# A change to a kernel

A Trainium2 kernel in Tile. Each change is traced through the code before it is run; then its result is given, and at the end why.

## The inputs

From the reference program:

~~~python
D_MODEL = 1024
BATCH = 1
SEQ = 256
DEPTH = 2
GRID_W = 64
CTX_LEN = 256
NORM_EPS = 1e-6
FFN_DIM = 4 * D_MODEL
HEAD_DIM = 64
RWKV_DIM = D_MODEL // 2
RWKV_HEADS = RWKV_DIM // HEAD_DIM
DECAY_LORA = 64
AAA_LORA = 64
GATE_LORA = 128
RWKV_COLS = 3 * RWKV_DIM + DECAY_LORA + AAA_LORA + GATE_LORA
RWKV_GN_EPS = 64e-5
DIFF_V = 2 * HEAD_DIM
DIFF_HEADS = (D_MODEL // 2) // DIFF_V
DIFF_QK = DIFF_HEADS * 2 * HEAD_DIM
DIFF_COLS = 2 * DIFF_QK + DIFF_HEADS * DIFF_V
HYB_IN = RWKV_COLS + DIFF_COLS
MIX_WIDTH = RWKV_DIM + DIFF_HEADS * DIFF_V
Q_BLOCK = 128
ROPE_BASE = 10000.0
ROPE_AXIS = HEAD_DIM // 2
D_INNER = 2 * D_MODEL
SSD_HEAD_DIM = 64
SSD_HEADS = D_INNER // SSD_HEAD_DIM
SSD_GROUPS = 8
SSD_HPG = SSD_HEADS // SSD_GROUPS
D_STATE = 128
CONV_W = 5
CONV_DIM = D_INNER + 2 * SSD_GROUPS * D_STATE
SSD_IN = D_INNER + CONV_DIM + SSD_HEADS
CHUNK = 128
N_EVEN = (DEPTH + 1) // 2
N_ODD = DEPTH // 2
kernel_name = "hybrid_rwkv7_diffattn_ssd_dit"
~~~

The reference program's inputs, by name, type and shape:

~~~text
x: float32 [1, 256, 1024]
c: float32 [1, 1024]
ctx: float32 [1, 256, 1024]
c_ctx: float32 [1024]
ada_w: float32 [2, 1024, 6144]
ada_b: float32 [2, 6144]
norm1_g: float32 [2, 1024]
norm2_g: float32 [2, 1024]
mlp_w1: float32 [2, 1024, 4096]
mlp_w2: float32 [2, 4096, 1024]
hy_w_in: float32 [1, 1024, 3328]
hy_w_out: float32 [1, 1024, 1024]
rwkv_mu: float32 [1, 1792]
rwkv_w0: float32 [1, 2, 512]
rwkv_w_up: float32 [1, 2, 64, 512]
rwkv_a0: float32 [1, 2, 512]
rwkv_a_up: float32 [1, 2, 64, 512]
rwkv_g_up: float32 [1, 128, 512]
rwkv_k_k: float32 [1, 512]
rwkv_k_a: float32 [1, 512]
rwkv_r_k: float32 [1, 8, 64]
rwkv_ln_w: float32 [1, 512]
rwkv_ln_b: float32 [1, 512]
diff_lq1: float32 [1, 64]
diff_lk1: float32 [1, 64]
diff_lq2: float32 [1, 64]
diff_lk2: float32 [1, 64]
diff_subln_g: float32 [1, 128]
ssd_w_in: float32 [1, 1024, 6176]
ssd_conv_w: float32 [1, 5, 4096]
ssd_conv_b: float32 [1, 4096]
ssd_dt_bias: float32 [1, 2, 32]
ssd_a_log: float32 [1, 2, 32]
ssd_d: float32 [1, 32]
ssd_norm_g: float32 [1, 2048]
ssd_w_out: float32 [1, 2048, 1024]
norm_f_g: float32 [1024]
~~~

## The kernel

This version passes the check below. Parts that the changes do not touch are left out, as marked.

~~~python
from contextlib import ExitStack
from itertools import chain, islice
import concourse.bass as bass
import concourse.tile as tile
from concourse import mybir
F32 = mybir.dt.float32
F32R = mybir.dt.float32r
I32 = mybir.dt.int32
AF = mybir.ActivationFunctionType
ALU = mybir.AluOpType
AX = mybir.AxisListType
PSUM = bass.MemoryType.PSUM
DRAM = bass.MemoryType.DRAM
ADD, SUB, MUL, MIN, MAX = ALU.add, ALU.subtract, ALU.mult, ALU.min, ALU.max
D = 1024
T = 256
NT = 512
EPS = 1e-6
GN_EPS = 64e-5
LAM0 = 0.8 - 0.6
NEG_E = -0.6065306597126334
PK = {}
# ... lines 23 to 30 left out
NPK = _o
def _cols(spec):
    d, o = {}, 0
    for n, w in spec:
        d[n] = (o, w)
        o += w
    return d, o
CT, NCT = _cols((("id", 128), ("ones", 128), ("bones", 128), ("mf", 128), ("mb", 128), ("cm", 256)))
CA, NCA = _cols((("perm", 128), ("cos", 256), ("sin", 256)))
CS, NCS = _cols((("trif", 128), ("trib", 128), ("strf", 128), ("strb", 128)))
def build(ctx: ExitStack, tc, xT, cT, pk_d, ct_d, ca_d, cs_d, lora_d, gup_d, cb_d, ada_w, adaT, w_in, w_out, w1, w2,
# ... lines 42 to 44 left out
    def dump(name, ap):
        if dbg is not None and name in dbg:
            nc.sync.dma_start(out=dbg[name], in_=ap)
    const = ctx.enter_context(tc.tile_pool(name="const", bufs=1))
    main = ctx.enter_context(tc.tile_pool(name="main", bufs=1))
    gen = ctx.enter_context(tc.tile_pool(name="gen", bufs=2))
    cm = ExitStack()
    mid = cm.enter_context(tc.tile_pool(name="mid", bufs=1, side="right"))
    dram = ctx.enter_context(tc.tile_pool(name="dram", bufs=1, space=DRAM))
    def ps_pools(stack, *bufs, names=("mm", "g", "ch")):
        for n, b in zip(names, bufs):
            PS[n] = stack.enter_context(tc.tile_pool(name=f"ps_{n}", bufs=b, space=PSUM, reuse_waits="tile"))
    PS = {}
    def mm(o, l, r, start=True, stop=True):
        pe.matmul(o, lhsT=l, rhs=r, start=start, stop=stop)
    def tt(o, a, b, op):
        dve.tensor_tensor(o, a, b, op)
    def ts(o, a, s1, op0, s2=None, op1=None):
        if op1 is None:
            dve.tensor_scalar(o, a, s1, None, op0)
        else:
            dve.tensor_scalar(o, a, s1, s2, op0, op1)
    def stt(o, a, s, b, op0, op1):
        dve.scalar_tensor_tensor(o, a, s, b, op0, op1)
    def actf(o, i, f, scale=1.0, bias=0.0, **kw):
        act.activation(out=o, in_=i, func=f, scale=scale, bias=bias, **kw)
    def psm(shape, name="mm"):
        return PS["mm"].tile(shape, F32, name=name, tag="mm")
    def psg(shape, name="g"):
        return PS["g"].tile(shape, F32, name=name, tag="g")
    def psc(shape, name="ch"):
        return PS["ch"].tile(shape, F32, name=name, tag="ch")
    pk = const.tile([128, NPK], F32, name="pk")
    nc.sync.dma_start(out=pk, in_=pk_d)
    ct = const.tile([128, 256], F32, name="ct")
    nc.sync.dma_start(out=ct, in_=ct_d[:, 0:256])
    def PV(n):
        o, w = PK[n]
        return pk[:, o:o + w]
    ident, ones = ct[:, 0:128], ct[:, 128:256]
    def rsqrt(x, scale, eps, n, tag):
        y, xh, t = (gen.tile([128, n], F32, name="nw_" + k, tag=tag + k) for k in "yxt")
# ... lines 87 to 100 left out
    def w_raw_tile(shape):
        return wpool.tile(shape, F32, name="wraw", tag="raw", bufs=3)
    def w_raw(view, shape, q=nc.sync):
        r = w_raw_tile(shape)
        q.dma_start(out=r, in_=view)
        return r
    def w_split(raw, shape, eng=dve, cp=False):
        h = wpool.tile(shape, F32R, name="wh", tag="wh", bufs=3)
        l = wpool.tile(shape, F32R, name="wl", tag="wl", bufs=3)
        if cp:
            pool.tensor_copy(h, raw)
        else:
            actf(h, raw, AF.Copy)
        eng.tensor_tensor(l, raw, h.bitcast(F32), SUB)
        return h, l
    def kview(w):
        return w.rearrange("(p j) n -> p j n", j=8)
    def fview(w):
        return w.rearrange("(j p) n -> p j n", p=128)
    def w_tiles(view, c0, n, eng=dve, npool=0, ncp=0):
        for b in range(0, n, 128):
            w = min(128, n - b)
            yield w_split(w_raw(view[:, :, c0 + b:c0 + b + w], [128, 8, w]), [128, 8, w],
                          pool if b < 128 * npool else eng, b < 128 * ncp)
    def gemm(ps, wt, rh, rl, n0, n1, k0=0, start=True, stop=True):
        h, l = wt
        for k in range(8):
            st, sp = start and k == 0, stop and k == 7
            mm(ps, h[:, k], rh[:, k0 + k, n0:n1], st, False)
            mm(ps, h[:, k], rl[:, k0 + k, n0:n1], False, False)
            mm(ps, l[:, k], rh[:, k0 + k, n0:n1], False, sp)
    csil = const.tile([128, 8, 32], F32, name="csil")
    cth = const.tile([128, 16], F32, name="cth")
# ... lines 134 to 137 left out
    mods = [const.tile([128, 6, 2, 8], F32, name=f"mods{l}") for l in range(2)]
    def ada(jobs, alloc, w, ahead=3, q=None):
        tiles = [(l, m, j, c) for l, m in jobs for j in range(8) for c in range(0, D, w)]
        raws = []
        n = w // 8
        def load():
            if tiles:
                l, m, j, c = tiles.pop(0)
                r = alloc([128, w], "araw")
                (nc.sync if q is None else q).dma_start(
                    out=r, in_=ada_w.rearrange("(p j) n -> p j n", j=8)[:, j, m * D + c:m * D + c + w])
                raws.append(r)
        for _ in range(ahead):
            load()
        for l, m in jobs:
# ... lines 153 to 161 left out
            row = gen.tile([128, 2, 128], F32, name="adarow", tag="adarow", bufs=1)
# ... lines 163 to 169 left out
    def ada_rows(jobs, p, bufs, ahead, q, W):
        cb = p.tile([128, 2, D], F32, name="cb")
# ... lines 172 to 180 left out
        tiles = [(l * 6 + m - 5, j, c) for l, m, _ in jobs for j in range(8) for c in range(0, D, W)]
        raws = []
        def load():
            if tiles:
                m, j, c = tiles.pop(0)
                raws.append(p.tile([128, W], F32, name="arow", tag="arow", bufs=bufs))
                q.dma_start(out=raws[-1], in_=adaT[m][:, j, c:c + W])
# ... lines 188 to 190 left out
        for l, m, ns in jobs:
            sums = gen.tile([128, 2, 8, n], F32, name="asum", tag="asum", bufs=1)
# ... lines 193 to 203 left out
            b = PK["adab"][0] + 48 * l + m * 8
            tt(o, sums[:, 0:ns, :, 0], pk[:, b:b + 8].unsqueeze(1).to_broadcast([128, ns, 8]), ADD)
    def run(*gs):
        while True:
            for g, n in gs:
                for _ in range(n):
                    if next(g, g) is g and g is gs[0][0]:
                        return
    def norm_acc(p, n):
        return [p.tile([128, T], F32, name=f"acc{n}"), None, 0]
    def norm_add(acc, x):
        a, _, n = acc
        acc[2] += 1
        if n == 0:
            actf(a, x, AF.Square)
        else:
            sq = gen.tile([128, T], F32, name="sq", tag="sq" if n < 7 else "nap", bufs=2)
            actf(sq, x, AF.Square)
            if n < 7:
                tt(a, a, sq, ADD)
            else:
                acc[1] = sq
    def norm_rstd(acc):
        ps = psg([128, 2], "nps")
        for i, a in enumerate(acc[0:2]):
            for q in range(2):
                mm(ps[:, q:q + 1], a[:, q * 128:q * 128 + 128], ones[:, 0:1], i == 0 and q == 0, i == 1 and q == 1)
        r = rsqrt(ps, 1.0 / D, EPS, 2, "nr")
        pb = psg([128, T], "npb")
        for q in range(2):
            mm(pb[:, q * 128:q * 128 + 128], r[:, q:q + 1].to_broadcast([128, 128]), ident)
        return pb
    def norm(x, accs, l, gname, m_sh, m_sc, hh, hl, ss, eng=dve):
        g = PV(gname)[:, l * 8:l * 8 + 8]
        pbs, gs = {}, {}
        for s in ss:
            pbs[s] = norm_rstd(accs[s])
            gs[s] = gen.tile([128, 8], F32, name="gs", tag="gs", bufs=2)
            stt(gs[s], mods[l][:, m_sc, s], 1.0, g, ADD, MUL)
        for j in range(8):
            yield
            for s in ss:
                c = slice(s * T, s * T + T)
                t = gen.tile([128, T], F32, name="nap", tag="nap", bufs=2)
# ... lines 248 to 251 left out
    def halloc():
        hh = main.tile([128, 8, NT], F32R, name="hh", tag="hh")
        hl = main.tile([128, 8, NT], F32R, name="hl", tag="hl")
        return hh, hl
    def residual(ps, x, l, m, j, accs=None, dst=None, ss=None):
        dst = dst or x
        for i, s in enumerate(ss or range(len(x))):
            stt(dst[s][:, j], ps[:, i * T:i * T + T], mods[l][:, m, s, j:j + 1], x[s][:, j], MUL, ADD)
            if accs is not None:
                norm_add(accs[s], dst[s][:, j])
    E2 = [slice(0, 64), slice(64, 128)]
    Q = lambda d, b: slice(64 * d + 32 * b, 64 * d + 32 * b + 32)
    with ExitStack() as c1:
# ... lines 265 to 267 left out
        reg = c1.enter_context(tc.tile_pool(name="reg", bufs=1))
        cr = reg.tile([128, NCT - 256], F32, name="cr")
        def CV(n):
            o, w = CT[n]
            return cr[:, o - 256:o - 256 + w]
        def r4(shape, name):
            return reg.tile(shape, F32, name=name, tag="r4", bufs=6)
        wv = kview(w_in)
        todo, ready = [], []
        def w_unit():
            w_ahead(3)
            return ready.pop(0)
        def w_ahead(n):
            while todo and len(ready) < n:
                v, c, k, eng = todo.pop(0)
                r, h, l = (reg.tile([128, 4, 128], dt, name=nm, tag=nm, bufs=b)
                           for nm, dt, b in (("rw", F32, 3), ("rh", F32R, 3), ("rl", F32R, 3)))
                nc.sync.dma_start(out=r, in_=v[:, k:k + 4, c:c + 128])
                actf(h, r, AF.Copy)
                eng.tensor_tensor(l, r, h.bitcast(F32), SUB)
                ready.append((h, l))
        def unit(ps, ah, al, k0, start, stop, c=slice(0, NT), wt=None):
            h, l = wt or w_unit()
            for k in range(4):
                mm(ps, h[:, k], ah[:, k0 + k, c], start and k == 0, False)
                mm(ps, h[:, k], al[:, k0 + k, c], False, False)
                mm(ps, l[:, k], ah[:, k0 + k, c], False, stop and k == 3)
        def in_half(ps, i):
            unit(ps, hh, hl, 4 * i, i == 0, i == 1)
        def enqueue(v, cols, ks=(0, 4), engs=(pool,)):
            todo.extend((v, c, k, engs[i % len(engs)]) for i, c in enumerate(cols) for k in ks)
        for k in (0, 4):
            enqueue(wv, [1536, 512], (k,), (dve,))
        enqueue(wv, [0, 1024], (0, 4), (dve,))
        for hp in range(1, 4):
            enqueue(wv, [512 + 128 * hp, 128 * hp, 1024 + 128 * hp], (0, 4), (dve,))
        enqueue(wv, [1664], (0, 4), (dve,))
        for hd in range(4):
            enqueue(wv, [1792 + 512 * i + 128 * hd for i in range(3)])
        def split(src, hi, lo):
            actf(hi, src, AF.Copy)
            tt(lo, src, hi.bitcast(F32), SUB)
        with tc.tile_pool(name="x0", bufs=1) as xp:
            x0 = [xp.tile([128, 8, T], F32, name=f"x0{s}") for s in range(2)]
# ... lines 312 to 314 left out
            araw = lambda sh, n: r4(sh, n) if next(i) % 3 else xp.tile(sh, F32, name=n, tag="araw", bufs=3)
# ... lines 316 to 319 left out
            for s in range(2):
# ... lines 321 to 326 left out
                gs[s] = gen.tile([128, 8], F32, name="gs", tag="gs", bufs=2)
                stt(gs[s], mods[0][:, 1, s], 1.0, PV("n1")[:, 0:8], ADD, MUL)
            for j in range(8):
                for s in range(2):
                    c = slice(s * T, s * T + T)
                    t = gen.tile([128, T], F32, name="nap", tag="nap", bufs=2)
# ... lines 333 to 339 left out
        mixd = dram.tile([128, 8, NT], F32, name="mixd")
        bond = [dram.tile([128, 4, T], F32, name=f"bond{i}") for i in range(2)]
        gated = dram.tile([128, 4, NT], F32, name="gated")
        vtd = dram.tile([NT, 512], F32, name="vtd")
        ard = dram.tile([128, 2, 4, 512], F32, name="ard")
        bkd = dram.tile([128, 4, 1024], F32, name="bkd")
        scr = [[dram.tile([128, 1024], F32, name=f"{n}scr{i}") for n in "LZY"] for i in range(2)]
        def ar_tile(p, name):
            return p.tile([128, 2, 4, 4, 2, 64], F32, name="AR", tag=name)
        def bk_tile(p, name):
            return p.tile([128, 4, 4, 4, 64], F32, name="BK", tag=name)
        R1, R0 = dict(AR=ar_tile(mid, "ar"), BK=bk_tile(mid, "bk")), {}
        for i, R in enumerate((R0, R1)):
            R["PC"] = reg.tile([128, 2, 4, 4], F32, name=f"PC{i}")
            R["TT"] = reg.tile([128, 4, 8, 64], F32, name=f"TT{i}")
        def rwkv_T(R, s, eng):
            L_, Z_, Y_ = scr[s]
            TT = R["TT"]
# ... lines 358 to 365 left out
            Z = r4([128, 32, 32], "Z")
            zf = Z.rearrange("p a b -> p (a b)")
            pool.memset(zf, 0.0)
            pool.memset(zf[:, 0:1024:33], 1.0)
            yield
            for q in range(31):
                n, m = 31 - q, q + 1
                tb = reg.tile([128, 256], F32, name="tb", tag="tb", bufs=1)
                t3 = tb[:, 0:n * m].rearrange("p (a b) -> p a b", b=m)
                eng.tensor_tensor(t3, Lp[:, q, q + 1:32].unsqueeze(2).to_broadcast([128, n, m]),
                                  Z[:, q, 0:m].unsqueeze(1).to_broadcast([128, n, m]), MUL)
                eng.tensor_tensor(Z[:, q + 1:32, 0:m], Z[:, q + 1:32, 0:m], t3, SUB)
                yield
# ... lines 379 to 382 left out
            ZX = r4([128, 4, 8, 32], "ZX")
# ... lines 384 to 400 left out
            for c2 in range(2):
# ... lines 402 to 409 left out
                actf(TT[Q(1, 1), c_, :, 0:32], xp_[Q(1, 1)], AF.Copy, scale=-1.0)
                pool.memset(TT[Q(0, 1), c_, :, 0:32], 0.0)
                pool.memset(TT[Q(1, 0), c_, :, 32:64], 0.0)
            yield
        nc.sync.dma_start(out=cr, in_=ct_d[:, 256:NCT])
        ca = reg.tile([128, NCA], F32, name="ca")
        nc.sync.dma_start(out=ca, in_=ca_d)
        with tc.tile_pool(name="prep", bufs=1) as pp:
            def ring(name, shape, bufs):
                return pp.tile(shape, F32, name=name, tag=name, bufs=bufs)
            lora = pp.tile([128, 1024], F32, name="lora")
            nc.sync.dma_start(out=lora, in_=lora_d)
            gup = pp.tile([128, 512], F32, name="gup")
            nc.sync.dma_start(out=gup, in_=gup_d)
            sm = pp.tile([128, 60], F32, name="sm")
# ... lines 425 to 434 left out
            wda = pp.tile([128, NT], F32, name="wda")
            sg = pp.tile([128, NT], F32, name="sg")
            e1s = [pp.tile([128, 2, 4, 66], F32, name=f"e1{i}") for i in range(2)]
            for e in e1s:
                e = e.rearrange("p d c t -> p (d c) t")
                pool.memset(e[:, :, 0:1], 1.0)
                pool.memset(e[:, :, 65:66], 1.0)
            rot = [0]
            def bank():
                rot[0] += 1
                return PS["x"].tile([128, NT], F32, name="inps", tag="x") if rot[0] % 3 == 0 else psm([128, NT], "inps")
            def shiftmix(n, o, ps=None):
                if ps is None:
                    ps = bank()
                    in_half(ps, 0)
                    yield
                    in_half(ps, 1)
                p3 = lambda a: a.rearrange("p (s t) -> p s t", s=2)
                actf(o, ps, AF.Identity, scale=mu1[:, n:n + 1])
                for i, j in ((slice(0, T - 1), slice(1, T)), (slice(1, T), slice(0, T - 1))):
                    stt(p3(o)[:, :, j], p3(ps)[:, :, i], muh[:, n:n + 1], p3(o)[:, :, j], MUL, ADD)
            def kk_norm(hp, k):
# ... lines 457 to 464 left out
                for q in range(4):
                    for e in range(2):
                        mm(kb[E2[e], q * 128:q * 128 + 128], rn[:, 2 * q + e:2 * q + e + 1].to_broadcast([128, 64]),
                           ident)
                kk2 = ring("kk2", [128, NT], 2)
# ... lines 470 to 472 left out
            def v_tok(hp, v):
                vp = psg([128, 4, 128], "vp")
                for q in range(4):
                    pe.transpose(vp[:, q], v[:, q * 128:q * 128 + 128], ident)
                vt = ring("vtk", [128, 4, 128], 2)
                actf(vt, vp, AF.Copy)
                nc.scalar.dma_start(
                    out=vtd.rearrange("(q p) c -> p q c", p=128)[:, :, hp * 128:hp * 128 + 128], in_=vt)
            def stream(hp, s, krv):
                R = (R0, R1)[s]
                cs_ = slice(s * T, s * T + T)
                k_ = krv[0][:, cs_]
                bd = lambda a: a.unsqueeze(1).to_broadcast([128, 2, T])
                cd = lambda a: a.rearrange("p d (c t) -> p d c t", t=64)
                c3 = lambda a: a.rearrange("p (c t) -> p c t", t=64)
                if s == 1:
                    AR, BK = R["AR"][:, :, hp], R["BK"][:, hp]
                else:
                    AR, BK = r4([128, 2, 4, 2, 64], "ARs"), r4([128, 4, 4, 64], "BKs")
# ... lines 492 to 505 left out
                for d in range(2):
                    sl = slice(None, None, 1 - 2 * d)
                    dve.tensor_tensor_scan(cs[:, d, sl], CV("cm"), lw[:, d, sl], 0.0, MUL, ADD)
                e1 = e1s[s]
                actf(e1[:, :, :, 1:65], cd(cs), AF.Exp)
                e2 = cs
                actf(e2, cs, AF.Exp, scale=-1.0)
# ... lines 513 to 521 left out
                for d in range(2):
                    stt(AR[:, d, :, 0], c3(kk2), 2.0, e1[:, d, :, 2 * d:2 * d + 64], MUL, MUL)
                for e in range(2):
                    ps = psc([128, 4, 64], "Lps")
                    for c in range(4):
                        for d in range(2):
                            l, r = BK[E2[e], c, 3 * d], AR[E2[e], d, c, 0]
                            mm(ps[E2[d], c], *((l, r) if d == 0 else (r, l)))
                    actf(R["TT"][:, :, 2 * hp + e], ps, AF.Copy)
                yield
                r_, v_ = krv[1][:, cs_], krv[2][:, cs_]
                pool.tensor_tensor(ka, cd(km_), cd(e2), MUL)
                for d in range(2):
                    pool.tensor_tensor(AR[:, d, :, 1], c3(r_), e1[:, d, :, 1:65], MUL)
                    ce = 1 + 63 * (1 - d)
                    actf(R["PC"][:, d, :, hp], e1[:, d, :, ce], AF.Copy)
                if s == 0:
                    nc.gpsimd.dma_start(out=ard[:, :, hp], in_=AR.rearrange("p d c i t -> p d (c i t)"))
                    nc.gpsimd.dma_start(out=bkd[:, hp], in_=BK.rearrange("p c i t -> p (c i t)"))
                bsum = gen.tile([128, T], F32, name="bsum", tag="sq", bufs=2)
                pool.tensor_tensor(bsum, km_[:, 0], km_[:, 1], ADD)
                stt(bsum, bsum, rkh[:, hp:hp + 1], r_, MUL, MUL)
                bp = psg([128, T], "bp")
                mm(bp, CV("bones"), bsum)
                bo = reg.tile([128, T], F32, name="bo", tag="bo", bufs=2)
                tt(bo, v_, bp, MUL)
                nc.sync.dma_start(out=bond[s][:, hp], in_=bo)
            def gate(hp):
                gp = psg([128, NT], "gt")
                mm(gp, gup[:, hp * 128:hp * 128 + 128], sg)
                gs_ = ring("smq", [128, NT], 2)
                actf(gs_, gp, AF.Copy)
                nc.scalar.dma_start(out=gated[:, hp], in_=gs_)
# ... lines 555 to 578 left out
            krvs, kks, early = [], [], []
            T1, T0 = rwkv_T(R1, 1, dve), rwkv_T(R0, 0, dve)
            after = {}
            step = lambda g, n=1: lambda: [next(g, None) for _ in range(n)]
            for hp in range(4):
                K = (lambda hp: (yield from kk_norm(hp, krvs[hp][0])))(hp)
# ... lines 585 to 593 left out
            A = ada([(0, m) for m in range(2, 5)], lambda sh, n: ring("arow", sh, 3), D, 2)
# ... lines 595 to 605 left out
        at = c1.enter_context(tc.tile_pool(name="at", bufs=1, reuse_waits="tile"))
        S = at.tile([128, 2, 4, 2, 64], F32, name="S")
        pool.memset(S.rearrange("p d h e v -> p (d h e v)"), 0.0)
        def rwkv_pre(R, s, st, G):
            chs = (st, 3 - st)
            G["tok"] = r4([128, 2, 4, 128], "tok")
            UV = G["UV"] = at.tile([128, 2, 8, 64], F32, name="UV", tag="UV", bufs=2)
            for d in range(2):
                c = chs[d]
                bk = lambda q, hp: R["BK"][q, hp, c, 2 * d:2 * d + 2].rearrange("p a t -> p (a t)")
                t0 = s * T + 64 * c
                nc.scalar.dma_start(out=UV[E2[1 - d], d], in_=vtd[t0:t0 + 64].rearrange("t (h v) -> t h v", h=8))
                G[d] = r4([128, 2, 4, 128], "GM")
                m_ = CV(("mf", "mb")[d]).unsqueeze(1).to_broadcast([128, 4, 128])
                gps = [(psc if s else psg)([128, 4, 128], "gp") for _ in range(2)]
                for hp in range(4):
                    for e in range(2):
                        mm(gps[e][:, hp], bk(E2[e], hp), R["AR"][E2[e], d, hp, c].rearrange("p a t -> p (a t)"))
                for e in range(2):
                    tt(G[d][:, e], gps[e], m_, MUL)
                    yield
                tk = (psc if s else psg)([128, 4, 128], "tk")
                for hp in range(4):
                    pe.transpose(tk[:, hp], bk(slice(0, 128), hp), ident)
                actf(G["tok"][:, d], tk, AF.Copy)
                yield
        def rwkv_step(R, st, G, s):
            chs = (st, 3 - st)
            UV = G["UV"]
            first = s == 1 and st == 0
            ar = lambda d, hp, i: R["AR"][:, d, hp, chs[d], i]
            sv = lambda d, hp: S[:, d, hp].rearrange("p e v -> p (e v)")
            rp = psc([128, 8, 64], "rp")
            for h in range(8):
                for d in range(2):
                    q = E2[1 - d]
                    mm(rp[E2[d], h], G[d][q, h % 2, h // 2, 0:64], UV[q, d, h], h == 0, first and h == 7)
            if not first:
                for hp in range(4):
                    for d in range(2):
                        mm(rp[E2[d], 2 * hp:2 * hp + 2].rearrange("p e v -> p (e v)"), ar(d, hp, 0), sv(d, hp),
                           False, hp == 3)
            r_ = at.tile([128, 8, 64], F32, name="r_", tag="r_")
            actf(r_, rp, AF.Copy)
            yp = psc([128, 8, 64], "yp")
            if not first:
                for hp in range(4):
                    for d in range(2):
                        mm(yp[E2[chs[d] // 2], 2 * hp:2 * hp + 2].rearrange("p e v -> p (e v)"), ar(d, hp, 1),
                           sv(d, hp), hp == 0, False)
            yield
            up = psc([128, 8, 64], "up")
            for h in range(8):
                for d in range(2):
                    mm(up[E2[d], h], R["TT"][E2[d], chs[d], h], r_[E2[d], h])
            actf(UV[E2[0], 0], up[E2[0]], AF.Copy, scale=-1.0)
            actf(UV[E2[1], 1], up[E2[1]], AF.Copy, scale=-1.0)
            yield
            if st < 3 or s == 1:
                sp = psc([128, 2, 4, 64], "sp")
                for d in range(2):
                    for h in range(8):
                        e = h % 2
                        mm(sp[E2[e], d, h // 2], G["tok"][:, d, h // 2, 64 * e:64 * e + 64], UV[:, d, h])
                for e in range(2):
                    q = E2[e]
                    Sd = S[q, :, :, e]
                    tt(Sd, sp[q], Sd, ADD)
                    for d in range(2):
                        pc = R["PC"][q, d, chs[d]].unsqueeze(2).to_broadcast([64, 4, 64])
                        tt(Sd[:, d], Sd[:, d], pc, MUL)
            yield
            for h in range(8):
                for d in range(2):
                    mm(yp[E2[chs[d] // 2], h], G[d][:, h % 2, h // 2, 64:128], UV[:, d, h], first and h == 0, h == 7)
            if st < 2:
                actf(R["Y"][:, st], yp, AF.Copy)
            else:
                tt(R["Y"][:, 3 - st], yp, R["Y"][:, 3 - st], ADD)
            yield
        def rwkv_chain():
            G = {}
            yield from rwkv_pre(R1, 1, 0, G)
            for i in range(8):
                R, st, s = (R1, i, 1) if i < 4 else (R0, i - 4, 0)
                if st == 0:
                    R["Y"] = at.tile([128, 2, 8, 64], F32, name="Y", tag=f"Y{s}")
# ... lines 693 to 696 left out
                P = rwkv_pre(R1 if j < 4 else R0, int(j < 4), j % 4, Gn) if j < 8 else iter(())
                for k, _ in enumerate(rwkv_step(R, st, G, s)):
                    for _ in range((2, 2, 1, 1)[k]):
                        next(P, None)
                    yield
                G = Gn
        def load_r0():
            R0["AR"], R0["BK"] = ar_tile(main, "hh"), bk_tile(main, "hl")
            for d in range(2):
                nc.sync.dma_start(out=R0["AR"][:, d].rearrange("p h c i t -> p (h c i t)"),
                                  in_=ard[:, d].rearrange("p h n -> p (h n)"))
                nc.sync.dma_start(out=R0["BK"][:, 2 * d:2 * d + 2].rearrange("p h c i t -> p (h c i t)"),
                                  in_=bkd[:, 2 * d:2 * d + 2].rearrange("p h n -> p (h n)"))
        def rwkv_ln(R, i):
            Y = R["Y"][:, i]
            sm8 = lambda n: gen.tile([128, 8], F32, name=n, tag=n)
            mean, var = sm8("lnm"), sm8("lnv")
            b8 = lambda a: a.unsqueeze(2).to_broadcast([128, 8, 64])
            dve.tensor_reduce(mean, Y, AX.X, ADD)
            ts(mean, mean, -1.0 / 64, MUL)
            tt(Y, Y, b8(mean), ADD)
            sq = at.tile([128, 8, 64], F32, name="lnsq", tag="r_")
            actf(sq, Y, AF.Square)
            dve.tensor_reduce(var, sq, AX.X, ADD)
            yield
            r = rsqrt(var, 1.0 / 64, GN_EPS, 8, "ln")
            tt(Y, Y, b8(r), MUL)
            yield
        def rwkv_out(R, s):
            cs_ = slice(s * T, s * T + T)
            for hp in range(4):
# ... lines 728 to 732 left out
                t1 = reg.tile([128, T], F32, name="ot", tag="ot", bufs=2)
                bo = gen.tile([128, T], F32, name="bo", tag="nap", bufs=2)
                ga_ = gen.tile([128, T], F32, name="ga_", tag="sq", bufs=2)
# ... lines 736 to 746 left out
        pa = ca_.enter_context(tc.tile_pool(name="pa", bufs=1, reuse_waits="tile"))
        def ring(name, shape, bufs):
            return pa.tile(shape, F32, name=name, tag=name, bufs=bufs)
        AV = lambda n: ca[:, CA[n][0]:CA[n][0] + CA[n][1]]
        lam = pa.tile([128, 4], F32, name="lam")
        sub8 = pa.tile([128, 1], F32, name="sub8")
        ts(sub8, PV("sub"), 1.0 - LAM0, MUL)
        pv = PV("lam")
        lp = pa.tile([128, 2, 64], F32, name="lamp")
        for i in range(2):
            tt(lp[:, i], pv[:, i * 128:i * 128 + 64], pv[:, i * 128 + 64:i * 128 + 128], MUL)
        dve.tensor_reduce(lam[:, 0:2], lp, AX.X, ADD)
        actf(lam[:, 0:2], lam[:, 0:2], AF.Exp)
        tt(lam[:, 2:3], lam[:, 1:2], lam[:, 0:1], SUB)
        ts(lam[:, 2:3], lam[:, 2:3], -LAM0, ADD)
        H = {}
        def proj(hd):
            qT, kT, qr, vt = H[hd] = [ring(n, sh, 2) for n, sh in (
                ("qT", [128, NT]), ("kT", [128, NT]), ("qr", [128, T]), ("vt", [128, 4, 128]))]
            def rope(dst, o):
                rp = psg([128, T], "rope")
                mm(rp, AV("perm"), dst[:, 0:T])
                t = gen.tile([128, T], F32, name="rt", tag="nap", bufs=2)
                tt(t, rp, AV("sin"), MUL)
                tt(o, dst[:, 0:T], AV("cos"), MUL)
                tt(o, o, t, ADD)
# ... lines 773 to 790 left out
        def att_a(hd, s, qi):
            qT, kT, qr, vt = H[hd][:4]
            k0 = NT - (NT if s == 0 else T)
            P = []
            scs = [psg([128, NT], "sc") for _ in range(2)]
            if s == 0:
                for m, q in enumerate(E2):
                    mm(scs[m][:, 0:T], qr[q, qi * 128:qi * 128 + 128], kT[q, 0:T])
            for m, q in enumerate(E2):
                mm(scs[m][:, T:NT], qT[q, s * T + qi * 128:s * T + qi * 128 + 128], kT[q, T:NT])
            for m in range(2):
                sc = scs[m]
                st_ = gen.tile([128, 4], F32, name="st_", tag=f"st{m}")
                dve.tensor_reduce(st_[:, 0:1], sc[:, k0:NT], AX.X, MAX)
                ts(st_[:, 1:2], st_[:, 0:1], -0.125, MUL)
                pt = ring(f"pt{m}", [128, NT], 2)
                actf(pt[:, k0:NT], sc[:, k0:NT], AF.Exp, scale=0.125, bias=st_[:, 1:2], accum_out=st_[:, 2:3])
                P.append((pt, st_))
            for pt, st_ in P:
                dve.reciprocal(st_[:, 3:4], st_[:, 2:3])
            (p0, s0), (p1, s1) = P
            tt(s1[:, 3:4], s1[:, 3:4], lam[:, 2:3], MUL)
# ... lines 813 to 815 left out
        def att_b(hd, s, qi, p0):
            wp = psg([128, 4, 128], "awt")
            ks = slice(0 if s == 0 else 2, 4)
            for k in range(4)[ks]:
                pe.transpose(wp[:, k], p0[:, k * 128:k * 128 + 128], ident)
            wt_ = ring("awt", [128, 4, 128], 2)
            actf(wt_[:, ks], wp[:, ks], AF.Copy)
            return wt_
        def att_c(hd, s, qi, wt_):
            vt = H[hd][3]
            if (s, qi) == (1, 0):
                H[hd] += [ring("O", [128, 2, 2, 128], 2), gen.tile([128, 4], F32, name="ssq", tag="ssq")]
            O, ssq = H[hd][4:]
            op = psg([128, 128], "aop")
            k0 = 0 if s == 0 else 2
            for k in range(k0, 4):
                mm(op, wt_[:, k], vt[:, k], k == k0, k == 3)
            actf(O[:, s, qi], op, AF.Copy)
            junk = reg.tile([128, 128], F32, name="junk", tag="junk")
            actf(junk, O[:, s, qi], AF.Square, accum_out=ssq[:, 2 * s + qi:2 * s + qi + 1])
        def att_d(hd):
            O, ssq = H[hd][4:]
            r = rsqrt(ssq, 1.0 / 128, EPS, 4, "an")
            for s in range(2):
                for qi in range(2):
                    i = 2 * s + qi
                    ts(O[:, s, qi], O[:, s, qi], r[:, i:i + 1], MUL)
        def att_e(hd):
            O = H[hd][4]
            op = psg([128, NT], "aot")
            for i in range(4):
                pe.transpose(op[:, i * 128:i * 128 + 128], O[:, i // 2, i % 2], ident)
            t1 = ring("at1", [128, NT], 1)
            ts(t1, op, sub8, MUL)
            nc.sync.dma_start(out=mixd[:, 4 + hd], in_=t1)
        def attention():
# ... lines 852 to 854 left out
            P = iter(())
            for i in range(len(us) + 3):
                if i < len(us) and i % 4 == 0:
                    for c in P:
                        yield c
                    P = proj(i // 4 + 1) if i < 12 else iter(())
# ... lines 861 to 873 left out
        def merge(main_, fill, share):
            b = 0.0
            for _ in main_:
                b += share
                while b > 0:
                    c = next(fill, None)
                    if c is None:
                        break
                    b -= c
        def mix_in(ks):
            for k in ks:
                c = slice(T if k < 4 else 0, NT)
                ma = aw.tile([128, NT], F32, name="ma", tag="ma", bufs=2)
                nc.sync.dma_start(out=ma[:, c], in_=mixd[:, k, c])
                split(ma[:, c], mh[:, k, c], ml[:, k, c])
                yield 0
        kept = {}
        def out_proj(k0, js, ss=(0, 1)):
            n = T * len(ss)
            for j in js:
                ps = psm([128, n], "wo")
                wt = kept.pop(j, None) or w_unit()
                if ss == (1,) and j > 4:
                    kept[j] = wt
                unit(ps, mh, ml, k0, True, True, slice(ss[0] * T, ss[0] * T + n), wt)
                residual(ps, X, 0, 2, j, nrm if k0 == 0 else None, None, ss)
                if ss == (0,):
                    w_ahead(len(ready) + 1)
                yield 2.6 * len(ss) / 2
        F = attention()
        C = rwkv_chain()
# ... lines 905 to 920 left out
        mh = mid.tile([128, 8, NT], F32R, name="mh", tag="ar")
        ml = mid.tile([128, 8, NT], F32R, name="ml", tag="bk")
        xm = cm.enter_context(tc.tile_pool(name="xm", bufs=1, side="right", reuse_waits="tile"))
        X = [xm.tile([128, 8, T], F32, name=f"x{s}") for s in range(2)]
# ... lines 925 to 927 left out
        aw = c1.enter_context(tc.tile_pool(name="aw", bufs=1, reuse_waits="tile"))
        wov = fview(w_out)
        def w_out_tiles():
            for j in range(0, 8, 2):
                enqueue(wov, (128 * j, 128 * j + 128), (4,))
                enqueue(wov, (128 * j, 128 * j + 128), (0,))
            yield from mix_in(range(4, 8))
            yield from out_proj(4, (0, 1))
            yield from mix_in(range(4))
            yield from out_proj(0, (0, 1), (1,))
            for j in range(2, 8, 2):
                yield from out_proj(4, (j, j + 1))
                yield from out_proj(0, (j, j + 1), (1,))
        W = w_out_tiles()
        with ExitStack():
# ... lines 943 to 949 left out
            run((W, 1))
            enqueue(wov, range(0, 640, 128), (0,), ((dve, pool), (pool,))[1])
            hh, hl = halloc()
            hh, hl = halloc()
            n2 = lambda s: norm(X, nrm, 0, "n2", 3, 4, hh, hl, (s,), (dve, pool)[0 >> s & 1])
            N1, N0 = n2(1), n2(0)
            run((out_proj(0, (5, 6, 7, 0, 1, 2, 3, 4), (0,)), 1), (N1, 1))
# ... lines 957 to 964 left out
    wpool = ctx.enter_context(tc.tile_pool(name="w", bufs=2, reuse_waits="tile"))
    def gemm_first(pss, wts, rh, rl, n, lat_norm=None):
        m = n % NT or T
        def prods(ps, wt, k, c, start, stop):
            if len(wt) == 1:
                if k % 2:
                    for i, b in enumerate((rh, rl)):
                        for j in (k - 1, k):
                            mm(ps[32 * (j % 4):32 * (j % 4) + 32, c], wt[0][:, j], b[:, j, c].bitcast(F32),
                               start and i == 0, stop and i == 1)
                return
            for i, (a, b) in enumerate(((0, rh), (0, rl), (1, rh))):
                mm(ps[:, c], wt[a][:, k], b[:, k, c], start and i == 0, stop and i == 2)
        if lat_norm:
            next(lat_norm)
            for ps, wt in zip(pss, wts):
                for k in range(8):
                    prods(ps, wt, k, slice(T, n), k < (1, 4)[len(wt) == 1], False)
            run((lat_norm, 1))
        for k in range(8):
            for ps, wt in zip(pss, wts):
                prods(ps, wt, k, slice(0, m), not lat_norm and k == 0, k >= (7, 4)[len(wt) == 1])
    def mlp(l, x, pool_, hh, hl, accs, lat_norm=None, rstd=None, dst=None, fill=None, next_norm=None):
# ... lines 988 to 991 left out
        def m1(c, n=0):
            if c > 3:
                return
            if c not in hid:
                p, th, tl = (pool_, f"hid_h{c % 2}", f"hid_l{c % 2}") if c % 2 or l else (mid, "ar", "bk")
                hid[c] = [p.tile([128, 8, nt], F32R, name="hid", tag=t) for t in (th, tl)]
                up[c] = enumerate(w_tiles(wv1, c * 1024, 1024, npool=0 if c else 1, ncp=0 if c or l else 0))
# ... lines 999 to 1004 left out
            for ps, (i, _) in zip(pss, its):
                r = pool_.tile([128, nt], F32, name="relu", tag="relu", bufs=3)
                if rstd is None:
                    actf(r, ps, AF.Relu)
                else:
                    sh = gen.tile([128, 1], F32, name="sh", tag="sh", bufs=3)
# ... lines 1011 to 1013 left out
                h, q = hid[c][0][:, i], pool_.tile([128, nt], F32, name="sqr", tag="sqr", bufs=2)
# ... lines 1015 to 1054 left out
    late = ctx.enter_context(tc.tile_pool(name="late", bufs=1, reuse_waits="tile"))
    xl = late.tile([128, 8, T], F32, name="xl")
    cx = ExitStack()
    xcp = cx.enter_context(tc.tile_pool(name="xcp", bufs=1, reuse_waits="tile"))
    xc = xcp.tile([128, 8, T], F32, name="xc")
    nrm = [norm_acc(xcp, s) for s in range(2)]
    with tc.tile_pool(name="mlp0", bufs=1, reuse_waits="tile") as mp:
        AD = ada_rows([(0, 5, 2), (1, 0, 2), (1, 1, 2)] + [(1, m, 1) for m in range(2, 6)], mp, 2, 2, (nc.sync, nc.gpsimd, nc.scalar)[0], 512)
        h2 = []
        def next_norm(s):
            if s:
                h2[:] = halloc()
            yield from norm([xl, xc], nrm, 1, "n1", 0, 1, *h2, (s,), (dve, pool)[0 >> s & 1])
# ... lines 1068 to 1070 left out
    X = [xl, xc]
    dump("x2", xl)
    hh, hl = h2
    ORDER = "abeababeab"
    sv = kview(s_in)
    ov = [fview(s_out[i * 1024:i * 1024 + 1024]) for i in range(2)]
    E = lambda i: (dve, pool)[i]
# ... lines 1078 to 1084 left out
    def w_next():
        while specs and len(split_) < 1 + 1:
            split_.extend(w_tiles(*specs.pop(0)))
        return split_.pop(0)
# ... lines 1089 to 1092 left out
    with ExitStack() as c1:
        sp = c1.enter_context(tc.tile_pool(name="ssd", bufs=1, reuse_waits="tile"))
        cst = sp.tile([128, NCS], F32, name="cst")
        nc.sync.dma_start(out=cst, in_=cs_d)
        SV = lambda n: cst[:, CS[n][0]:CS[n][0] + CS[n][1]]
        yg = sp.tile([128, 16, T], F32, name="yg")
        dts = sp.tile([128, 4, 64], F32, name="dts")
        om = sp.tile([128, 2, 64], F32, name="om")
        cst_tok = sp.tile([128, 2, 64], F32, name="cst_tok")
        csd = dram.tile([64, T], F32, name="csd")
        cwh = sp.tile([128, 160], F32, name="cwh")
        cbh = sp.tile([128, 32], F32, name="cbh")
        ts(cwh, PV("cw"), 0.5, MUL)
        ts(cbh, PV("cb"), 0.5, MUL)
        def t1k(shape, name, **kw):
            return sp.tile(shape, F32, name=name, tag="t1k", bufs=4)
        def t2k(shape, name, **kw):
            return sp.tile(shape, F32, name=name, tag="t2k", bufs=4)
        ps = done.pop(0)
        sel = sp.tile([128, 32], F32, name="sel")
# ... lines 1113 to 1122 left out
        actf(e, e, AF.Exp, scale=-1.0)
# ... lines 1124 to 1134 left out
        av = sp.tile([128, 64], F32, name="av")
# ... lines 1136 to 1154 left out
        omL, eT = (sp.tile([128, 64], F32, name=n) for n in ("omL", "eT"))
# ... lines 1156 to 1168 left out
        def conv(ps, t, o, ns):
            p3 = lambda a: a.rearrange("p (s t) -> p s t", s=ns)
            a = t2k([128, ns * T], "cva")
            w = lambda k: cwh[:, 5 * t + k:5 * t + k + 1]
            actf(a, ps, AF.Identity, scale=w(2), bias=cbh[:, t:t + 1])
            for d in (-2, -1, 1, 2):
                i, j = slice(max(d, 0), T + min(d, 0)), slice(max(-d, 0), T - max(d, 0))
                stt(p3(a)[:, :, j], p3(ps)[:, :, i], w(d + 2), p3(a)[:, :, j], MUL, ADD)
            th = t2k([128, ns * T], "cvt")
            actf(th, a, AF.Tanh)
            stt(o, th, 1.0, a, ADD, MUL)
        def stage_a(g):
            BT = sp.tile([128, NT], F32, name="BT", tag="BT", bufs=2)
            CT_ = sp.tile([128, T], F32, name="CT_", tag="CT_", bufs=2)
            xs = sp.tile([128, 2, NT], F32, name="xs", tag="xs", bufs=2)
            sz = sp.tile([128, 2, T], F32, name="sz", tag="sz", bufs=2)
# ... lines 1185 to 1211 left out
        def decays(g):
            cs = sp.tile([128, 2, 4, T], F32, name="csb", tag="csb", bufs=1)
            nc.sync.dma_start(
                out=cs, in_=csd.rearrange("(d h) t -> d h t", d=2)[:, 4 * g:4 * g + 4].partition_broadcast(128))
            eL = sp.tile([128, 2, 2, T], F32, name="eL", tag="eL", bufs=2)
# ... lines 1217 to 1220 left out
            Rs = [sp.tile([128, 2, 4, 128], F32, name="R", tag="R", bufs=4) for _ in range(2)]
# ... lines 1222 to 1233 left out
        def stage_b(g):
# ... lines 1235 to 1242 left out
            CB = sp.tile([128, 2, 2, 128], F32, name="CB", tag="CB", bufs=1)
            for d in range(2):
                tt(CB[:, d], cb, SV(("trif", "trib")[d]).unsqueeze(1).to_broadcast([128, 2, 128]), MUL)
            xd = sp.tile([128, 2, 2, 256], F32, name="xd", tag="xd", bufs=1)
            xo = sp.tile([128, 2, 2, 256], F32, name="xo", tag="xo", bufs=1)
            xw = sp.tile([128, 2, 256], F32, name="xw", tag="xw", bufs=1)
# ... lines 1249 to 1269 left out
            H = sp.tile([128, 2, 2, 256], F32, name="H", tag="H", bufs=2)
# ... lines 1271 to 1324 left out
        for g in range(8):
            A, B = stage_a(g + 1) if g < 7 else iter(()), stage_b(g)
            E_ = decays(g + 1) if g < 7 else iter(())
# ... lines 1328 to 1333 left out
            if g == 6:
                yh = main.tile([128, 16, T], F32R, name="yh", tag="hh")
                yl = main.tile([128, 16, T], F32R, name="yl", tag="hl")
# ... lines 1337 to 1343 left out
    X = [xl]
    accs = [norm_acc(late, i) for i in range(2)]
    with tc.tile_pool(name="mlp1", bufs=1, reuse_waits="tile") as mp:
        hh, hl = (mp.tile([128, 8, T + 2], F32R, name=n, tag=n) for n in ("uh", "ul"))
        rstd = mp.tile([128, T], F32, name="rstd")
        gs = mp.tile([128, 8], F32, name="gs1")
# ... lines 1350 to 1363 left out
    ot = main.tile([128, 8, T], F32, name="ot", tag="hl")
# ... lines 1365 to 1369 left out
    pbs = main.tile([128, T], F32, name="pbs", tag="hh")
# ... lines 1371 to 1378 left out
def _np_consts():
# ... lines 1380 to 1382 left out
    def put(n, a):
        for spec, c in tabs:
            if n in spec:
                o, w = spec[n]
                c[:a.shape[0], o:o + w] = a
    p = np.arange(128)[:, None]
    put("id", np.eye(128, dtype=f))
    put("id64", np.tile(np.eye(64, dtype=f), (2, 1)))
# ... lines 1391 to 1418 left out
    put("cm", np.tile((np.arange(256) % 64 != 0).astype(f)[None], (128, 1)))
# ... lines 1420 to 1425 left out
def _layout(inp):
# ... lines 1427 to 1430 left out
    def put(n, a):
        o, w = PK[n]
        pk[:, o:o + w] = a
    pj = lambda v: v.reshape(-1, 128, 8).transpose(1, 0, 2).reshape(128, -1)
    jp = lambda v: v.reshape(-1, 128).T
    rep = lambda v: np.tile(v.reshape(1, -1), (128, 1))
# ... lines 1437 to 1457 left out
    def cols(w):
        r, n = w.shape
        return np.ascontiguousarray(w.reshape(r, 128, 8).transpose(0, 2, 1)).reshape(r, n)
# ... lines 1461 to 1464 left out
    arrs = dict(
        xT=tr(g["x"][0]), cT=tr(g["ctx"][0]), pk=pk, ct=ct, ca=ca, cs=cs, lora=lora, gup=g["rwkv_g_up"][0],
        cb=np.tile(np.concatenate([g["c"].reshape(-1), g["c_ctx"].reshape(-1)]), (128, 1)),
# ... lines 1468 to 1471 left out
def kernel(**inputs):
# ... lines 1473 to 1477 left out
    for name, a in _layout(inputs).items():
        arrays[f"in_{name}_dram"] = a
        args.append(nc.dram_tensor(f"in_{name}_dram", a.shape, mybir.dt.from_np(a.dtype), kind="ExternalInput").ap())
    args.append(nc.dram_tensor("out_0_dram", (128, 8, T), F32, kind="ExternalOutput").ap())
# ... lines 1482 to 1488 left out
~~~

## The check

Each version is built for the chip and then run in the instruction-level simulator with its race detector on. The run must end, and the outputs must be finite and agree with the reference within bounds. A version can fail by a data race, a semaphore race, a deadlock, NaN or inf, wrong values, a read of memory that it has not written, or a refusal by the build. The simulator fills memory that was never written with NaN and refuses most reads of bytes that still belong to an earlier tile. Tile gives a tile its slot at its first write; tiles of one tag take their slots in the order in which the code first writes them, while other ready work may be reordered; a deadlock over slots is found when the kernel is built. The race detector takes semaphore waits and drains, with what follows from them, as order. Queue order serves between TensorE's matmuls and transposes, except in the row-tile case below; on another engine it does not order a compute instruction's write after an earlier compute instruction's read, whatever the distance. It also counts as data races, when nothing orders them, two engines on one PSUM bank and 32-partition quadrant, reads included; two matmuls from different row tiles of one tiling mode into one bank and quadrant; and two Pool instructions in which different Q7 cores both read or both write the same 16 partitions, the cores being counted from each operand's start partition. A wait on an engine's compute instruction covers its earlier compute instructions. Most reads of SBUF or PSUM bytes last written under another tensor's name are refused, padding included.

## Change 1, to the kernel above

~~~diff
--- before.py
+++ after.py
@@ -534,7 +534,7 @@
                 for d in range(2):
                     pool.tensor_tensor(AR[:, d, :, 1], c3(r_), e1[:, d, :, 1:65], MUL)
                     ce = 1 + 63 * (1 - d)
-                    actf(R["PC"][:, d, :, hp], e1[:, d, :, ce], AF.Copy)
+                    actf(R["PC"][:, d, ::1 - 2 * d, hp], e1[:, d, :, ce], AF.Copy)
                 if s == 0:
                     nc.gpsimd.dma_start(out=ard[:, :, hp], in_=AR.rearrange("p d c i t -> p d (c i t)"))
                     nc.gpsimd.dma_start(out=bkd[:, hp], in_=BK.rearrange("p c i t -> p (c i t)"))
@@ -604,8 +604,8 @@
         cp.close()
         ps_pools(c1, 3, 3, names=("g", "ch"))
         at = c1.enter_context(tc.tile_pool(name="at", bufs=1, reuse_waits="tile"))
-        S = at.tile([128, 2, 4, 2, 64], F32, name="S")
-        pool.memset(S.rearrange("p d h e v -> p (d h e v)"), 0.0)
+        S = at.tile([128, 2, 4, 64], F32, name="S")
+        pool.memset(S.rearrange("p d h v -> p (d h v)"), 0.0)
         def rwkv_pre(R, s, st, G):
             chs = (st, 3 - st)
             G["tok"] = r4([128, 2, 4, 128], "tok")
@@ -633,26 +633,24 @@
             chs = (st, 3 - st)
             UV = G["UV"]
             first = s == 1 and st == 0
-            ar = lambda d, hp, i: R["AR"][:, d, hp, chs[d], i]
-            sv = lambda d, hp: S[:, d, hp].rearrange("p e v -> p (e v)")
+            ar = lambda d, h, i: R["AR"][E2[h % 2], d, h // 2, chs[d], i]
+            sv = lambda d, h: S[E2[h % 2], d, h // 2]
             rp = psc([128, 8, 64], "rp")
             for h in range(8):
                 for d in range(2):
                     q = E2[1 - d]
                     mm(rp[E2[d], h], G[d][q, h % 2, h // 2, 0:64], UV[q, d, h], h == 0, first and h == 7)
             if not first:
-                for hp in range(4):
+                for h in range(8):
                     for d in range(2):
-                        mm(rp[E2[d], 2 * hp:2 * hp + 2].rearrange("p e v -> p (e v)"), ar(d, hp, 0), sv(d, hp),
-                           False, hp == 3)
+                        mm(rp[E2[d], h], ar(d, h, 0), sv(d, h), False, h == 7)
             r_ = at.tile([128, 8, 64], F32, name="r_", tag="r_")
             actf(r_, rp, AF.Copy)
             yp = psc([128, 8, 64], "yp")
             if not first:
-                for hp in range(4):
+                for h in range(8):
                     for d in range(2):
-                        mm(yp[E2[chs[d] // 2], 2 * hp:2 * hp + 2].rearrange("p e v -> p (e v)"), ar(d, hp, 1),
-                           sv(d, hp), hp == 0, False)
+                        mm(yp[E2[chs[d] // 2], h], ar(d, h, 1), sv(d, h), h == 0, False)
             yield
             up = psc([128, 8, 64], "up")
             for h in range(8):
@@ -667,13 +665,8 @@
                     for h in range(8):
                         e = h % 2
                         mm(sp[E2[e], d, h // 2], G["tok"][:, d, h // 2, 64 * e:64 * e + 64], UV[:, d, h])
-                for e in range(2):
-                    q = E2[e]
-                    Sd = S[q, :, :, e]
-                    tt(Sd, sp[q], Sd, ADD)
-                    for d in range(2):
-                        pc = R["PC"][q, d, chs[d]].unsqueeze(2).to_broadcast([64, 4, 64])
-                        tt(Sd[:, d], Sd[:, d], pc, MUL)
+                tt(S, sp, S, ADD)
+                tt(S, S, R["PC"][:, :, st].unsqueeze(3).to_broadcast([128, 2, 4, 64]), MUL)
             yield
             for h in range(8):
                 for d in range(2):
~~~

### Trace

1. The hunks, in order.
- Hunk 1: the ScalarE copy into `R["PC"]` ([128, 2, 4, 4], pool `reg`) writes the chunk axis with step `1 - 2 * d`, so reversed for d = 1.
- Hunk 2: `S` in pool `at` shrinks from [128, 2, 4, 2, 64] to [128, 2, 4, 64]; the Pool memset follows the new shape.
- Hunk 3a: `ar` and `sv` now slice 64 partitions, `E2[h % 2]`. The state matmuls into `rp` (tag "ch") become 16 of K = 64, in place of 8 of K = 128.
- Hunk 3b: the same for the opening matmuls into `yp` (tag "ch"), with start at `h == 0`.
- Hunk 4: six VectorE ops on halves of `S` become two over all 128 partitions, reading `sp` (PSUM) and `R["PC"][:, :, st]`.

2. Hunk 1 with the read in hunk 4. Does `PC[:, d, st]` hold what `PC[:, d, chs[d]]` held? For d = 0 the step is 1, so position st holds chunk st = `chs[0]`. For d = 1 the step is -1, so source chunk c lands at position 3 - c. Position st then holds chunk 3 - st = `chs[1]`. By hand for d = 1: st = 0 gives chunk 3, st = 1 gives 2, st = 3 gives 0. All 2 × 4 × 4 elements per partition are still written over hp = 0..3, under the same name. The reversed axis is a free axis with step -4 elements, so dim 0 still carries the partitions. The Trainium skill does not say whether ScalarE accepts a negative output step; this stays open as a small chance of refusal. The value mapping closes.

3. Hunk 2. Per partition, `S` drops from 2·4·2·64·4 = 4096 bytes to 2048 bytes, so space is no concern. The memset covers `(d h v)` = 512 elements, the whole tile, before any read. The old layout was block-diagonal: partitions `E2[e]` were only updated at index e, and the other blocks stayed zero. The new layout keeps only the non-zero blocks.

4. Hunk 4. `sp` is [128, 2, 4, 64] fp32, 2048 bytes, one bank. The loop `mm(sp[E2[e], d, h // 2], ...)` over d = 0, 1 and h = 0..7 fills both halves, both d and all four hp, so `tt(S, sp, S, ADD)` reads nothing unwritten. It has one PSUM input only, which is legal. The second op has two SBUF inputs, both starting at partition 0, and a broadcast of [128, 2, 4] to [128, 2, 4, 64] with three free dims. Both ops touch the tile `S`, so Tile orders them against each other and against the matmuls that read `S`; no hand-written wait is removed. The arithmetic equals the old (S + sp) · PC on each half.

5. Hunk 3a, values. The old product summed `AR[p, t] · S[p, e, v]` over 128 partitions, and only p in `E2[e]` contributed. The new `mm(rp[E2[d], h], ar(d, h, 0), sv(d, h), False, h == 7)` sums over `E2[h % 2]` only, with hp = h // 2. Shapes: lhsT [64, 64], rhs [64, 64], output [64, 64]; both operands start at the same partition. The sum is the same. Written-bits: the first group has start at `h == 0` for each d, which clears the bank on that half. The later h overwrite their columns and set the bits, so the state matmuls accumulate. The numbers agree if the writes are ordered.

6. Hunk 3a, row tiles. The Trainium skill page "TensorE: Matmul & The Clock Gate" states that the row position comes from where `lhsT` and `rhs` start in SBUF, and the column position from where the output starts in PSUM. `rp` is [128, 8, 64] fp32, 2048 bytes, one bank. The first call has s = 1, st = 0, so `first` is true and this loop is skipped. The second call (s = 1, st = 1) runs it:
- h = 0, d = 0: row 0, column 0, quadrants 0–1.
- h = 0, d = 1: row 0, column 64, quadrants 2–3.
- h = 1, d = 0: row 64, column 0, quadrants 0–1.
- h = 1, d = 1: row 64, column 64, quadrants 2–3.
- h = 4, d = 0: row 0, quadrants 0–1, after row 64 wrote there at h = 3.
- h = 7, d = 1: row 64, quadrants 2–3, after row 0 at h = 6.

Each quadrant pair of the one bank is written in turn from row tile 0 and row tile 64, all in the same 64 × 64 mode.

7. Is there a collision with the group just before? That group uses `q = E2[1 - d]`, so row 64 writes quadrants 0–1 and row 0 writes quadrants 2–3: one row tile per quadrant, which is why it was sound. Its last write to quadrants 0–1 (h = 7, d = 0) comes from row 64. The new h = 0, d = 0 matmul writes those quadrants from row 0, also in 64 × 64 mode, two instructions later. The old follower had K = 128, one row tile in another mode. So the first conflicting pair appears even before h = 1.

8. Does anything order these pairs? All are TensorE instructions in a row, with no other engine's instruction between them that gives a wait. Within one PSUM tile, as here, Tile gives two TensorE instructions queue order only, and leaves it to the author to keep row tiles of one mode apart where they write the same bank and quadrant, for instance by giving each row tile its own PSUM tile. The Trainium skill page "PSUM — Partial Sum Buffer" states that different row tiles may not access one bank at once and that software must synchronise them; it reports a collision error at four or more fp32 columns, and these write 64. The check says queue order does not serve across row tiles and counts such a pair as a data race. The code observes this elsewhere: `gps` allocates one tile per e, and `stream` takes a new `psc` tile `"Lps"` inside `for e in range(2)`. Part of `rwkv_chain` is left out, but the printed loop has no wait inside it. The suspicion follows through to a race.

9. Hunk 3b. At st = 1, `chs = (1, 2)`, so d = 0 writes `yp[E2[0]]` and d = 1 writes `yp[E2[1]]`. Start at h = 0 clears each half once, the other h overwrite, and the later K = 128 group accumulates; the values hold. The row again alternates with `h % 2` into one bank and the same quadrants, which is a second race of the same kind, later in the same step.

10. Weighing. Index mappings, shapes, coverage and written-bits all hold, and no pool or slot order changes, so a deadlock is not expected. The negative output step on ScalarE is a possible refusal but is not shown by any line. The cross-row-tile writes into `rp` occur on every schedule, at the second `rwkv_step`, ahead of those into `yp`. The forecast is a data race in the `rp` bank.

Verdict before the run: it fails with a data race (chance of passing: 5 in 100).

### Result

The version failed with a data race.

~~~text
PsumBankConflict: PSUM bank conflict (core 0): PE WRITE(rp_3197) and the earlier PE WRITE(rp_3197) both use PSUM bank 7, partitions 0-31, and nothing orders them: the earlier instruction is PE instruction #1349 and engine PE is only synchronized with PE instructions through #1330. PSUM collision: two Tensor Engine matmuls from different row tiles (stationary operands at SBUF partitions 64 and 0, tiling mode 64x64) write the same PSUM bank quadrant (partitions 0-63 and 0-63) without ordering. The PE array runs different row tiles of one tiling mode concurrently; on trn2 this is NRT error 1004 (PSUM_COLLISION) at 4 or more fp32 columns per matmul and silently wrong sums at 1-2 columns.
Prior Instruction I-3212 :  PE Matmult out=[dt.float32@rp_3197_set+448:[[512, 64], [1, 64]]] in=[dt.float32@UV_2928_set+65984:[[1024, 64], [1, 64]], dt.float32@GM_2930_set+66432:[[1024, 64], [1, 64]]] start_tensor_calc=False stop_tensor_calc=False tile_size=(64, 64) tile_position=(64, 0) 
Current Instruction I-3214 :  PE Matmult wait:S[DVE_49]>=555 out=[dt.float32@rp_3197_set:[[512, 64], [1, 64]]] in=[dt.float32@S_2030_set:[[512, 64], [1, 64]], dt.float32@AR_424_set+128:[[4096, 64], [1, 64]]] start_tensor_calc=False stop_tensor_calc=False tile_size=(64, 64) tile_position=(0, 0) 
~~~

## Why change 1 failed

Another version passed the same check. Against the failing version:

~~~diff
--- before.py
+++ after.py
@@ -604,8 +604,10 @@
         cp.close()
         ps_pools(c1, 3, 3, names=("g", "ch"))
         at = c1.enter_context(tc.tile_pool(name="at", bufs=1, reuse_waits="tile"))
-        S = at.tile([128, 2, 4, 64], F32, name="S")
-        pool.memset(S.rearrange("p d h v -> p (d h v)"), 0.0)
+        S = at.tile([128, 2, 4, 2, 64], F32, name="S")
+        pool.memset(S.rearrange("p d h e v -> p (d h e v)"), 0.0)
+        SC = at.tile([128, 2, 4, 64], F32, name="SC")
+        pool.memset(SC.rearrange("p d h v -> p (d h v)"), 0.0)
         def rwkv_pre(R, s, st, G):
             chs = (st, 3 - st)
             G["tok"] = r4([128, 2, 4, 128], "tok")
@@ -633,24 +635,26 @@
             chs = (st, 3 - st)
             UV = G["UV"]
             first = s == 1 and st == 0
-            ar = lambda d, h, i: R["AR"][E2[h % 2], d, h // 2, chs[d], i]
-            sv = lambda d, h: S[E2[h % 2], d, h // 2]
+            ar = lambda d, hp, i: R["AR"][:, d, hp, chs[d], i]
+            sv = lambda d, hp: S[:, d, hp].rearrange("p e v -> p (e v)")
             rp = psc([128, 8, 64], "rp")
             for h in range(8):
                 for d in range(2):
                     q = E2[1 - d]
                     mm(rp[E2[d], h], G[d][q, h % 2, h // 2, 0:64], UV[q, d, h], h == 0, first and h == 7)
             if not first:
-                for h in range(8):
+                for hp in range(4):
                     for d in range(2):
-                        mm(rp[E2[d], h], ar(d, h, 0), sv(d, h), False, h == 7)
+                        mm(rp[E2[d], 2 * hp:2 * hp + 2].rearrange("p e v -> p (e v)"), ar(d, hp, 0), sv(d, hp),
+                           False, hp == 3)
             r_ = at.tile([128, 8, 64], F32, name="r_", tag="r_")
             actf(r_, rp, AF.Copy)
             yp = psc([128, 8, 64], "yp")
             if not first:
-                for h in range(8):
+                for hp in range(4):
                     for d in range(2):
-                        mm(yp[E2[chs[d] // 2], h], ar(d, h, 1), sv(d, h), h == 0, False)
+                        mm(yp[E2[chs[d] // 2], 2 * hp:2 * hp + 2].rearrange("p e v -> p (e v)"), ar(d, hp, 1),
+                           sv(d, hp), hp == 0, False)
             yield
             up = psc([128, 8, 64], "up")
             for h in range(8):
@@ -665,8 +669,10 @@
                     for h in range(8):
                         e = h % 2
                         mm(sp[E2[e], d, h // 2], G["tok"][:, d, h // 2, 64 * e:64 * e + 64], UV[:, d, h])
-                tt(S, sp, S, ADD)
-                tt(S, S, R["PC"][:, :, st].unsqueeze(3).to_broadcast([128, 2, 4, 64]), MUL)
+                tt(SC, sp, SC, ADD)
+                tt(SC, SC, R["PC"][:, :, st].unsqueeze(3).to_broadcast([128, 2, 4, 64]), MUL)
+                actf(S[E2[0], :, :, 0], SC[E2[0]], AF.Copy)
+                dve.tensor_copy(S[E2[1], :, :, 1], SC[E2[1]])
             yield
             for h in range(8):
                 for d in range(2):
~~~

The message names the pair. I-3212 is the last `mm(rp[E2[d], h], G[d][q, ...], UV[q, d, h], ...)` for d = 0: output offset 448 = 7·64, and `UV` offset 65984 = 64·1024 + 448, so partition 64. I-3214 is the new `mm(rp[E2[d], h], ar(d, h, 0), sv(d, h), ...)` at h = 0, d = 0, from partition 0; `AR` offset 128 is chunk 1, so st = 1. Both are 64x64 and write partitions 0-63 of bank 7. The wait on `DVE_49`, likely for `S`, leaves PE synchronized only through #1330, short of #1349.

The rule, in the message and in the Trainium skill page "PSUM — Partial Sum Buffer", which agree: different row tiles of one tiling mode must not write one bank and quadrant unordered. At 64 columns that page gives error 1004, so on a chip the run would end with that error if they overlap (not run).

The earlier line stands in the passing kernel too. There each half of `rp` got one row tile, and its follower had K = 128, another mode.

The repair restores `R["AR"][:, d, hp, chs[d], i]` and the block-diagonal `S`, fed from `SC` by two copies. That removes the row-tile alternation from `rp` and `yp`, a cure under the stated rule.

The trace in hindsight. Step 7 decided it by naming the reported pair: h = 7, d = 0 from row 64, then h = 0, d = 0 from row 0, two instructions later (I-3212, I-3214). Step 6 took s = 1, st = 1 as the second call with part of `rwkv_chain` left out; `AR` offset 128 confirms st = 1. Step 8 did not foresee the `DVE_49` wait on I-3214, which does not reach #1349. Step 2's doubt is settled for build and simulator: the passing version keeps `::1 - 2 * d`; on a chip, not run. Step 9's `yp` race was not reached, and the passing version lacks it.

To carry over. When a K = 128 matmul is split into K = 64 halves, list the operand start partition, tiling mode and output bank and quadrant for each new matmul and for the group just before it. Two row tiles of one mode writing the same bank and quadrant are not ordered by the TensorE queue.
